# Interleave kernel: opening DRAM-to-DRAM transfer removed, first output half stored in two pieces, store semaphore counts derived from the piece list

A Trainium2 kernel in Tile, reviewed for correctness before it was run.

## The reference

~~~python
import numpy as np
def setup_inputs():
    batch, seq, dim = 32, 256, 1024
    return {
        "x": np.random.randn(batch, seq, dim).astype(np.float32),
        "y": np.random.randn(batch, seq, dim).astype(np.float32),
    }
def reference(x: np.ndarray, y: np.ndarray) -> np.ndarray:
    batch, seq, dim = x.shape
    result = np.zeros((batch, seq, dim * 2), dtype=np.float32)
    result[..., 0::2] = x
    result[..., 1::2] = y
    return result.astype(np.float32)
import numpy as _np_drawn
_drawn = setup_inputs
def setup_inputs():
    _np_drawn.random.seed(255864058)
    return _drawn()
~~~

## The kernel before

This version passed the check below.

~~~python
import concourse.bass as bass
import concourse.tile as tile
from concourse import mybir
def _interleave(nc, x, y, out):
    P = 128
    W = 8192
    H = W // 2
    total = 1
    for s in x.shape:
        total *= s
    n = total // (P * W)
    assert n * P * W == total
    def rows(ap, names, k):
        flat = ap.rearrange("b s d -> (b s d)")
        return flat[k * names : (k + 1) * names].rearrange("(p w) -> p w", p=P)
    fp32 = mybir.dt.float32
    xt = [nc.alloc_sbuf_tensor(f"xt{b}", [P, W], fp32).ap() for b in (0, 1)]
    yt = [nc.alloc_sbuf_tensor(f"yt{b}", [P, W], fp32).ap() for b in (0, 1)]
    ot = [nc.alloc_sbuf_tensor(f"ot{b}", [P, W], fp32).ap() for b in (0, 1)]
    xsem = [nc.alloc_semaphore(f"xsem{b}") for b in (0, 1)]
    hsem = nc.alloc_semaphore("hsem")
    tsem = nc.alloc_semaphore("tsem")
    ysem = [nc.alloc_semaphore(f"ysem{b}") for b in (0, 1)]
    woven = nc.alloc_semaphore("woven")
    osem = [nc.alloc_semaphore(f"osem{b}") for b in (0, 1)]
    xs = [rows(x, P * W, k) for k in range(n)]
    ys = [rows(y, P * W, k) for k in range(n)]
    os_ = [rows(out, 2 * P * W, k) for k in range(n)]
    nc.sync.dma_start(out=xt[0][:, :H], in_=xs[0][:, :H]).then_inc(xsem[0], 16)
    few = (slice(0, P, P // 16), slice(0, 128))
    nc.scalar.dma_start(out=os_[0][few], in_=xs[0][few]).then_inc(tsem, 16)
    nc.scalar.dma_start(out=xt[0][:, H:], in_=xs[0][:, H:]).then_inc(hsem, 16)
    for k in range(n):
        b = k % 2
        if k >= 2:
            nc.sync.wait_ge(woven, 4 * (k - 2) + 3)
        if k:
            nc.sync.dma_start(out=xt[b], in_=xs[k]).then_inc(xsem[b], 16)
        if k >= 2:
            nc.sync.wait_ge(woven, 4 * (k - 2) + 4)
        nc.sync.dma_start(out=yt[b], in_=ys[k]).then_inc(ysem[b], 16)
    for k in range(n):
        b = k % 2
        for h in (0, 1):
            c = slice(h * H, (h + 1) * H)
            if h == 0:
                nc.vector.wait_ge(xsem[b], 16 * (k // 2 + 1))
            elif k == 0:
                nc.vector.wait_ge(hsem, 16)
            if k:
                nc.vector.wait_ge(osem[h], 16 * k)
            nc.vector.tensor_copy(out=ot[h][:, 0::2], in_=xt[b][:, c]).then_inc(woven, 1)
            if h == 0:
                nc.vector.wait_ge(ysem[b], 16 * (k // 2 + 1))
            nc.vector.tensor_copy(out=ot[h][:, 1::2], in_=yt[b][:, c]).then_inc(woven, 1)
    nc.scalar.wait_ge(tsem, 16)
    for k in range(n):
        for h in (0, 1):
            nc.scalar.wait_ge(woven, 4 * k + 2 * h + 2)
            nc.scalar.dma_start(
                out=os_[k][:, h * W : (h + 1) * W], in_=ot[h]
            ).then_inc(osem[h], 16)
    nc.scalar.wait_ge(osem[0], 16 * n)
    used = sorted(s.num for s in [*xsem, hsem, tsem, *ysem, woven, osem[0]])
    assert used == list(range(used[0], used[-1] + 1)), used
    nc.scalar.sem_clear(range(used[0], used[-1] + 1))
    nc.sync.nop(nofuse=True).wait_op(osem[1], 16 * n, "sem-ge").then_inc(
        osem[1], -16 * n
    )
def kernel_body(tc, x, y, out):
    nc = tc.nc
    tc.close()
    tc.compile()
    _interleave(nc, x, y, out)
    blocks = nc.main_func.blocks
    for engine in (mybir.EngineType.SP, mybir.EngineType.Activation):
        opening = blocks[0].instructions
        at, moved = next(
            (b, i)
            for b in blocks[1:]
            for i in b.instructions
            if i.engine == engine and i.opcode == "DMACopy"
        )
        assert not (moved.sync_info and moved.sync_info.on_wait)
        body = at.instructions
        body.remove(moved)
        gate = next(
            n
            for n, i in enumerate(opening)
            if i.engine == engine and i.opcode == "Drain"
        )
        opening.insert(gate, moved)
        at.instructions = body
        blocks[0].instructions = opening
_INS = ['x', 'y']
_OUTS = [((32, 256, 2048), 'float32')]
def kernel(**inputs):
    import numpy as _np
    import concourse.bacc as _bacc
    import concourse.tile as _tile
    from concourse import mybir as _mybir
    from concourse.bass_utils import run_bass_kernel_spmd as _run
    nc = _bacc.Bacc("TRN2", target_bir_lowering=False, num_devices=1)
    arrays, args = {}, []
    for name in _INS:
        a = _np.ascontiguousarray(inputs[name])
        if a.dtype.kind in "iu":
            a = a.astype(_np.int64)
        arrays[f"in_{name}_dram"] = a
        args.append(nc.dram_tensor(f"in_{name}_dram", a.shape, _mybir.dt.from_np(a.dtype), kind="ExternalInput").ap())
    for i, (shape, dtype) in enumerate(_OUTS):
        dt = _mybir.dt.from_np(_np.dtype(dtype))
        args.append(nc.dram_tensor(f"out_{i}_dram", shape, dt, kind="ExternalOutput").ap())
    with _tile.TileContext(nc) as tc:
        kernel_body(tc, *args)
    r = _run(nc, [arrays], core_ids=[0])
    got = tuple(r.results[0][f"out_{i}_dram"] for i in range(len(_OUTS)))
    return got[0]
~~~

## The change

The kernel interleaves two float32 tensors with hand-written semaphores over eight trips of double-buffered loads, strided VectorE copies and stores from the Activation queue. This version drops the small opening transfer into the output, so the first load on the Activation queue becomes the one hoisted into the opening block. The first stores are held until all of trip 0 is woven, and the first half-tile goes out as a quarter and a three-quarter piece. The helpers `parts` and `stored` give the pieces and the `osem` totals that every wait uses.

~~~diff
--- before.py
+++ after.py
@@ -18,18 +18,20 @@
     yt = [nc.alloc_sbuf_tensor(f"yt{b}", [P, W], fp32).ap() for b in (0, 1)]
     ot = [nc.alloc_sbuf_tensor(f"ot{b}", [P, W], fp32).ap() for b in (0, 1)]
     xsem = [nc.alloc_semaphore(f"xsem{b}") for b in (0, 1)]
     hsem = nc.alloc_semaphore("hsem")
-    tsem = nc.alloc_semaphore("tsem")
     ysem = [nc.alloc_semaphore(f"ysem{b}") for b in (0, 1)]
     woven = nc.alloc_semaphore("woven")
     osem = [nc.alloc_semaphore(f"osem{b}") for b in (0, 1)]
     xs = [rows(x, P * W, k) for k in range(n)]
     ys = [rows(y, P * W, k) for k in range(n)]
     os_ = [rows(out, 2 * P * W, k) for k in range(n)]
+    Q = W // 4
+    def parts(k, h):
+        return [slice(0, W)] if k or h else [slice(0, Q), slice(Q, W)]
+    def stored(k, h):
+        return 16 * sum(len(parts(j, h)) for j in range(k))
     nc.sync.dma_start(out=xt[0][:, :H], in_=xs[0][:, :H]).then_inc(xsem[0], 16)
-    few = (slice(0, P, P // 16), slice(0, 128))
-    nc.scalar.dma_start(out=os_[0][few], in_=xs[0][few]).then_inc(tsem, 16)
     nc.scalar.dma_start(out=xt[0][:, H:], in_=xs[0][:, H:]).then_inc(hsem, 16)
     for k in range(n):
         b = k % 2
         if k >= 2:
@@ -47,26 +49,26 @@
                 nc.vector.wait_ge(xsem[b], 16 * (k // 2 + 1))
             elif k == 0:
                 nc.vector.wait_ge(hsem, 16)
             if k:
-                nc.vector.wait_ge(osem[h], 16 * k)
+                nc.vector.wait_ge(osem[h], stored(k, h))
             nc.vector.tensor_copy(out=ot[h][:, 0::2], in_=xt[b][:, c]).then_inc(woven, 1)
             if h == 0:
                 nc.vector.wait_ge(ysem[b], 16 * (k // 2 + 1))
             nc.vector.tensor_copy(out=ot[h][:, 1::2], in_=yt[b][:, c]).then_inc(woven, 1)
-    nc.scalar.wait_ge(tsem, 16)
     for k in range(n):
         for h in (0, 1):
-            nc.scalar.wait_ge(woven, 4 * k + 2 * h + 2)
-            nc.scalar.dma_start(
-                out=os_[k][:, h * W : (h + 1) * W], in_=ot[h]
-            ).then_inc(osem[h], 16)
-    nc.scalar.wait_ge(osem[0], 16 * n)
-    used = sorted(s.num for s in [*xsem, hsem, tsem, *ysem, woven, osem[0]])
+            nc.scalar.wait_ge(woven, 4 * k + 2 * (h if k else 1) + 2)
+            for c in parts(k, h):
+                nc.scalar.dma_start(
+                    out=os_[k][:, h * W : (h + 1) * W][:, c], in_=ot[h][:, c]
+                ).then_inc(osem[h], 16)
+    nc.scalar.wait_ge(osem[0], stored(n, 0))
+    used = sorted(s.num for s in [*xsem, hsem, *ysem, woven, osem[0]])
     assert used == list(range(used[0], used[-1] + 1)), used
     nc.scalar.sem_clear(range(used[0], used[-1] + 1))
-    nc.sync.nop(nofuse=True).wait_op(osem[1], 16 * n, "sem-ge").then_inc(
-        osem[1], -16 * n
+    nc.sync.nop(nofuse=True).wait_op(osem[1], stored(n, 1), "sem-ge").then_inc(
+        osem[1], -stored(n, 1)
     )
 def kernel_body(tc, x, y, out):
     nc = tc.nc
     tc.close()
~~~

## The check

The check is the build for the chip, then a run in the instruction-level simulator with its race detector on. The run must end, and the outputs must be finite and agree with the reference within bounds. The ways it can end:

A. it passes
B. a data race: two accesses to the same memory (SBUF, PSUM or DRAM) that nothing orders, a PSUM bank conflict among them
C. a semaphore race: a wait that different increments can meet, or an increment or clear that is not ordered with a wait and can change what the wait sees
D. deadlock or hang: instructions wait on each other for ever, whether the build finds the cycle, the simulator stops, or the run times out
E. NaN or inf turns up in an output or on the way
F. wrong values: finite, but they differ from the reference by more than the check allows
G. a read of memory that was never written or still holds another tile's data, or an access out of bounds
H. the build refuses the kernel: no space, an operand or instruction that the hardware rules do not allow, or a check of the builder such as low-precision accumulation
I. the chip stops the program with an error

## The review, before the run

Sizes: `n` is 32·256·1024 / (128·8192) = 8, `W` = 8192, `H` = 4096, `Q` = 2048. The six SBUF tensors take 32 KiB each per partition, 192 KiB in all, unchanged.

**`osem[0]`, the semaphore whose counts change.** Trip 0 now issues two DMAs on it, and each later trip issues one. `stored(k, 0)` is 16·(k+1) for k ≥ 1, so VectorE waits for 32, 48, … 128, and the final wait is `stored(8, 0)` = 144. Issued increments are 32 + 7·16 = 144, which matches.

Two transfers in flight sharing one semaphore is the pattern that usually goes wrong. A wait for 16 could be met by a mix of their engine completions. No such wait exists: the first is 32 and needs both in full. The next increment comes from the trip 1 store, which waits for `woven` ≥ 6. That count is reached only after VectorE has passed its wait for 32. So no later increment can stand in for either piece.

**`osem[1]`.** `parts(k, 1)` is always one slice, so `stored(k, 1)` = 16k. The closing nop waits for 128 and subtracts 128, as before.

**`ot` reuse.** VectorE writes `ot[h]` for trip k only after `wait_ge(osem[h], stored(k, h))`, which covers every earlier store of that half. The second piece of trip 0 carries no wait of its own. It is issued in order from the Activation sequencer behind the `woven` ≥ 4 wait, so its read of `ot[0][:, Q:]` follows both copies.

**`woven`.** For k = 0 both halves wait for 4·0 + 2·1 + 2 = 4; for k ≥ 1 the expression is the old one. Trip 0's four copies need only `xsem[0]`, `hsem` and `ysem[0]`, and no `osem`, so holding the first store until 4 makes no cycle. The next dependence is VectorE at 32 on `osem[0]`, whose two stores precede the Activation wait for 6.

**Loads.** The SP loop is unchanged. `xt[b]` is overwritten after `woven` ≥ 4(k−2)+3, and `yt[b]` after 4(k−2)+4; these match the order x0, y0, x1, y1. `xsem[0]` gets 16 from the half load of trip 0, and `hsem` covers the other half.

**Hoisting.** The first Activation `DMACopy` is now the `hsem` load of `xt[0][:, H:]`. It carries no wait, so the assertion holds. SP already hoists the matching load of the lower half in the same way. Its consumer still waits on `hsem` ≥ 16, and the trip 2 overwrite is ordered through `woven` ≥ 3.

**Removed transfer.** The old copy wrote output bytes that a real store later replaced, behind a `tsem` wait. Transfer, wait and semaphore go together, so no dangling reference or DRAM overlap remains.

**Clearing.** The cleared set loses only `tsem`. Dropping one allocation from a consecutive sequence leaves it consecutive, so the range assertion should hold. Before the clear, Activation has waited for `woven` ≥ 32 and `osem[0]` ≥ 144. VectorE's waits precede its last copy. SP's last `woven` wait (24) precedes the final y load, which VectorE consumes. `osem[1]` stays outside the cleared range.

**Shapes and values.** The two pieces [0, 2048) and [2048, 8192) tile the half exactly, with the same slice on source and destination. All bytes of `ot[0]` are written by the even and odd copies. The arithmetic is pure fp32 copying.

The least trusted place is the pair of concurrent stores on `osem[0]`, closed by the wait for 32. Next is the newly hoisted load, closed by the identical SP case.

Chances: A 94%, B 1.5%, C 2%, D 0.5%, E 0.2%, F 0.5%, G 0.3%, H 0.8%, I 0.2%.

Forecast: A

## The result

The version passed the check. It also gave the right result on a Trainium2 chip.

## An earlier try

An earlier version of this change read memory that it had not written, or went out of bounds:

~~~text
RuntimeError: Attempt to read data for sbuf tensor yt0 (id: 8) accessed memory that's partially uninitialized
~~~

From that version to this one:

~~~diff
--- before.py
+++ after.py
@@ -19,38 +19,28 @@
     ot = [nc.alloc_sbuf_tensor(f"ot{b}", [P, W], fp32).ap() for b in (0, 1)]
     xsem = [nc.alloc_semaphore(f"xsem{b}") for b in (0, 1)]
     hsem = nc.alloc_semaphore("hsem")
-    tsem = nc.alloc_semaphore("tsem")
     ysem = [nc.alloc_semaphore(f"ysem{b}") for b in (0, 1)]
     woven = nc.alloc_semaphore("woven")
     osem = [nc.alloc_semaphore(f"osem{b}") for b in (0, 1)]
     xs = [rows(x, P * W, k) for k in range(n)]
     ys = [rows(y, P * W, k) for k in range(n)]
     os_ = [rows(out, 2 * P * W, k) for k in range(n)]
-    def load(tile, src, rows_read, sem):
-        wide = src.rearrange("(q r) w -> q (r w)", q=rows_read)
-        return nc.sync.add_instruction(
-            mybir.InstDMACopy(
-                name=nc.get_next_instruction_name(),
-                mode="Copy",
-                engine=mybir.EngineType.SP,
-                queue="qSPDynamicHW",
-                ins=nc.sync.lower_ap_dma(wide),
-                outs=nc.sync.lower_ap_dma(tile),
-            )
-        ).then_inc(sem, 16)
+    Q = W // 4
+    def parts(k, h):
+        return [slice(0, W)] if k or h else [slice(0, Q), slice(Q, W)]
+    def stored(k, h):
+        return 16 * sum(len(parts(j, h)) for j in range(k))
     nc.sync.dma_start(out=xt[0][:, :H], in_=xs[0][:, :H]).then_inc(xsem[0], 16)
-    few = (slice(0, P, P // 16), slice(0, 128))
-    nc.scalar.dma_start(out=os_[0][few], in_=xs[0][few]).then_inc(tsem, 16)
     nc.scalar.dma_start(out=xt[0][:, H:], in_=xs[0][:, H:]).then_inc(hsem, 16)
     for k in range(n):
         b = k % 2
         if k >= 2:
             nc.sync.wait_ge(woven, 4 * (k - 2) + 3)
         if k:
-            load(xt[b][:, :8064], rows(x, P * W, k)[:126,:].rearrange('p w -> (p w)')[:P*8064].rearrange('(p w) -> p w', p=P), P // 2, xsem[b])
+            nc.sync.dma_start(out=xt[b], in_=xs[k]).then_inc(xsem[b], 16)
         if k >= 2:
             nc.sync.wait_ge(woven, 4 * (k - 2) + 4)
-        load(yt[b][:, :8064], rows(y, P * W, k)[:126,:].rearrange('p w -> (p w)')[:P*8064].rearrange('(p w) -> p w', p=P), P // 2, ysem[b])
+        nc.sync.dma_start(out=yt[b], in_=ys[k]).then_inc(ysem[b], 16)
     for k in range(n):
         b = k % 2
         for h in (0, 1):
@@ -60,24 +50,24 @@
             elif k == 0:
                 nc.vector.wait_ge(hsem, 16)
             if k:
-                nc.vector.wait_ge(osem[h], 16 * k)
+                nc.vector.wait_ge(osem[h], stored(k, h))
             nc.vector.tensor_copy(out=ot[h][:, 0::2], in_=xt[b][:, c]).then_inc(woven, 1)
             if h == 0:
                 nc.vector.wait_ge(ysem[b], 16 * (k // 2 + 1))
             nc.vector.tensor_copy(out=ot[h][:, 1::2], in_=yt[b][:, c]).then_inc(woven, 1)
-    nc.scalar.wait_ge(tsem, 16)
     for k in range(n):
         for h in (0, 1):
-            nc.scalar.wait_ge(woven, 4 * k + 2 * h + 2)
-            nc.scalar.dma_start(
-                out=os_[k][:, h * W : (h + 1) * W], in_=ot[h]
-            ).then_inc(osem[h], 16)
-    nc.scalar.wait_ge(osem[0], 16 * n)
-    used = sorted(s.num for s in [*xsem, hsem, tsem, *ysem, woven, osem[0]])
+            nc.scalar.wait_ge(woven, 4 * k + 2 * (h if k else 1) + 2)
+            for c in parts(k, h):
+                nc.scalar.dma_start(
+                    out=os_[k][:, h * W : (h + 1) * W][:, c], in_=ot[h][:, c]
+                ).then_inc(osem[h], 16)
+    nc.scalar.wait_ge(osem[0], stored(n, 0))
+    used = sorted(s.num for s in [*xsem, hsem, *ysem, woven, osem[0]])
     assert used == list(range(used[0], used[-1] + 1)), used
     nc.scalar.sem_clear(range(used[0], used[-1] + 1))
-    nc.sync.nop(nofuse=True).wait_op(osem[1], 16 * n, "sem-ge").then_inc(
-        osem[1], -16 * n
+    nc.sync.nop(nofuse=True).wait_op(osem[1], stored(n, 1), "sem-ge").then_inc(
+        osem[1], -stored(n, 1)
     )
 def kernel_body(tc, x, y, out):
     nc = tc.nc
~~~

## Which parts matter

Each of these was run through the same check:

- the change without its part at lines 22 to 22 (from `tsem = nc.alloc_semaphore("tsem")`) of the kernel before: was refused by the build ("AssertionError: [100, 101, 102, 104, 105, 106, 107] /   line 118, in kernel: kernel_body(tc, *args) /   line 77, in kernel_body: _interleave(nc, x, y, out)")
- the change without its part at lines 51 to 51 (from `nc.vector.wait_ge(osem[h], 16 * k)`) of the kernel before: failed with a semaphore race ("SemaphoreRace: DVE (I-121) waits for semaphore $106 osem0 >= 16, which can be met by Activation (I-176) (incremented it to 16) and also by Activation (I-177) (incremented it to 32): on hardware the wait may pass after either.")

## Why

The version passes because every `osem[0]` threshold moves with the number of stores behind it, and because the removed transfer takes its wait and its semaphore with it.

**`osem[0]`.** `parts(0, 0)` has two slices and every other call gives one. The second trip's wait, `nc.vector.wait_ge(osem[h], stored(k, h))` with k = 1 and h = 0, therefore asks for 32. Both trip 0 stores must finish before it passes.

The third increment comes from the trip 1 store, which sits behind `woven` ≥ 6. `woven` cannot reach 6 until VectorE has passed its wait for 32, so no later store can fill the count. For k = 2 to 7 the waits are 48 to 128, and the final wait, `stored(n, 0)`, is 144 = 32 + 7·16.

A run shows the small slip. With the old `16 * k` left in place, the simulator reported that VectorE's wait for `osem0 >= 16` "can be met by Activation (I-176) (incremented it to 16) and also by Activation (I-177) (incremented it to 32)". That wait belongs to k = 1, h = 0, the only one whose value is 16 on `osem[0]`. Either piece could release it while the other still reads `ot[0]`. On `osem[1]` both forms give the same numbers.

**Final waits.** Leaving `16 * n` in the last Activation wait would ask for 128 of 144. By the count, the wait could pass, and the clear run, before the last increment. Not run.

**The cleared range.** `sem_clear` is given one contiguous range here, and the assertion demands that the listed semaphores fill it. `tsem` was allocated between `hsem` and `ysem`. With its allocation kept but its name gone from `used`, the build stopped with `[100, 101, 102, 104, 105, 106, 107]`, where 103 is the missing number. Removing the allocation closes the gap.

**Full loads.** The earlier try loaded `yt[b][:, :8064]`, while the copies read all 8192 columns. At k = 0, h = 1 the y copy reads columns 4096 to 8191 of `yt0`, of which 8064 to 8191 had never been written. The simulator's error names `yt0`. `xt[0]` was not the first to fail, because trip 0 fills it with two half loads. This version loads whole tiles with `nc.sync.dma_start(out=yt[b], in_=ys[k])`.

**First stores.** Both pieces sit behind `woven` ≥ 4. All of `ot[0]` is ready at 2, so the higher value only delays them; none of the four copies in trip 0 waits on `osem`, so there is no cycle. Keeping the old threshold there was not run. The slices [0, 2048) and [2048, 8192) match on source and destination, and the same `c` is used for both.

**Hoisted load.** The first Activation `DMACopy` is now the load counted by `hsem`. It has no wait, so the hoisting assertion holds, and VectorE still waits for `hsem` ≥ 16 before it reads that half.

**Not settled.** The runs show nothing about whether the change is faster, nor what the removed opening transfer was worth.

## On a chip

The simulator pass leaves DMA timing open, and here the version also gave the right result on a Trainium2 chip. The Trainium skill, page "DMA: Bandwidth & Descriptors", says that transfers in flight on one semaphore can fill a partial count between them; the code closes this for the two opening stores by waiting for the full 32. A single correct run does not by itself show that every timing is safe.

## The review in hindsight

The forecast was right. The deciding step was the `osem[0]` count: 32 for the second trip, the trip 1 store held behind `woven` ≥ 6, and 144 at the end. The review also stated the danger exactly, that "A wait for 16 could be met by a mix of their engine completions", and checked that no such wait remained. The run with `16 * k` restored failed at that wait, so the place named as least trusted was one that mattered.

The remark that dropping one allocation "leaves it consecutive" was right too. It was left at "should hold", though the allocation order settles it: with `tsem` gone, `ysem` follows `hsem` directly and every semaphore up to `osem[0]` is in the list. The run that kept the allocation shows how close this was to a build refusal.

## What to carry to other kernels

When one store becomes two on the same semaphore, recompute every later threshold on it, the closing wait and any subtraction included. Where both pieces can be in flight together, the first wait after the split must ask for the count before the split plus the full increments of both pieces, and no further increment may be able to stand in for either piece. When a semaphore is retired from code that clears a contiguous range, remove its allocation as well as its uses. When a load is narrowed, compare its columns with what each later copy reads, on every trip and for each buffer.
